# A change to a kernel

A Trainium2 kernel in Tile. Each change is traced through the code before it is run; then its result is given, and at the end why.

## The inputs

From the reference program:

~~~python
D_MODEL = 1024
BATCH = 1
SEQ = 1024
DEPTH = 1
HEAD_DIM = 64
N_HEADS = 4
BRANCH_W = N_HEADS * HEAD_DIM
N_BRANCH = 4
Q_BLOCK = 128
CMP_BLOCK = 32
SEL_BLOCK = 64
SEL_TOPK = 16
NSA_WINDOW = 512
SWA_WINDOW = 128
SWA_KV_HEADS = 2
RET_CHUNK = 128
RMS_EPS = 1e-6
LN_EPS = 1e-5
NEG_INF = -1e30
TINY = 1e-30
FORCED_SCORE = 1e4
IN_WIDTHS = (
    BRANCH_W, 6 * HEAD_DIM, 3 * N_HEADS, BRANCH_W,
    BRANCH_W, SWA_KV_HEADS * HEAD_DIM, SWA_KV_HEADS * HEAD_DIM, BRANCH_W,
    BRANCH_W, BRANCH_W, BRANCH_W, BRANCH_W,
    BRANCH_W, BRANCH_W, BRANCH_W, BRANCH_W,
)
IN_W = sum(IN_WIDTHS)
IN_OFFSETS = tuple(int(v) for v in np.cumsum(IN_WIDTHS)[:-1])
D_MIX = D_MODEL
D_CONF = D_MIX // 4
D_ATT = D_MIX // 4
D_SC = D_MIX // 4
D_POOL = D_MIX - D_CONF - D_ATT - D_SC
N_ATT_HEADS = D_ATT // HEAD_DIM
CONF_KERNEL = 31
SC_KERNEL = 3
POOL_WINDOWS = (2, 4, 8, 16)
N_POOL_GROUPS = len(POOL_WINDOWS)
POOL_GROUP_DIM = D_POOL // N_POOL_GROUPS
D_FF = 4 * D_MODEL
def setup_inputs(seed=0):
    out = dict(first_inputs(seed))
    for name, value in second_inputs(seed + 1).items():
        if name != "x":
            out[name + "_2"] = value
    return out
def setup_inputs(seed=0):
    import zlib
    import numpy as np
    out = dict(_drawn_inputs(seed))
    spreads = {}
    factors = {'b_ada': 3.53,
     'norm_g': 3.641,
     'cmp_pos': 8.0,
     'sink': 200.0,
     'b_forget_2': 8.0,
     'conf_ln_g_2': 3.643,
     'conf_ln_b_2': 21.35,
     'pool_scale_2': 2.775,
     'g_ple_pre_2': 5.764}
    for name, (base, spread) in spreads.items():
        noise = np.random.default_rng([zlib.crc32(name.encode()), seed]).standard_normal(out[name].shape)
        drawn = base * np.exp(spread * noise) if base else spread * noise
        out[name] = jnp.asarray(drawn.astype(out[name].dtype))
    for name, factor in factors.items():
        out[name] = (out[name] * factor).astype(out[name].dtype)
    return out
~~~

## The kernel

This version passes the check below. Parts that the changes do not touch are left out, as marked.

~~~python
from contextlib import ExitStack
import numpy as np
import concourse.bass as bass
import concourse.tile as tile
from concourse import mybir
from concourse._compat import with_exitstack
F32 = mybir.dt.float32
F32R = mybir.dt.float32r
AF = mybir.ActivationFunctionType
ALU = mybir.AluOpType
AX = mybir.AxisListType
PSUM = bass.MemoryType.PSUM
DRAM = bass.MemoryType.DRAM
P = 128
S = 1024
D = 1024
NT = S // P
KC = D // P
NEG = -1e30
# ... lines 20 to 26 stand in the diff
    f = np.float32
    p = np.arange(P)[:, None]
    c = {}
    rel = p + 896 - np.arange(1024)[None, :]
    c["trel"] = np.where(rel >= 0, -rel, NEG)
    rel = p + 512 - np.arange(640)[None, :]
    c["wrel"] = np.where((rel >= 0) & (rel < 512), -rel, NEG)
    rel = p + 128 - np.arange(256)[None, :]
    b = np.where((rel >= 0) & (rel < 128), -rel, NEG)
    c["brel"], c["brel2"] = b[:, :128], b[:, 128:]
    t = (np.arange(NT)[None, :, None] * P + p[:, :, None])
    dist = t - (np.arange(32)[None, None, :] * 32 + 31)
    c["crel"] = np.where(dist >= 0, -dist, NEG).reshape(P, 256)
    lg = np.log(f(1.0) - np.asarray(2.0 ** (-5.0 - np.arange(4)), f)).astype(f)
    i = np.arange(P)
    diff = (i[None, :] - i[:, None]).astype(f)
    c["dm"] = np.concatenate([np.where(diff >= 0, np.exp(lg[h] * np.maximum(diff, 0)), 0) for h in range(4)], 1)
    xi = np.exp(lg[:, None] * (i + 1)[None, :].astype(f)).astype(f)
    c["xi"] = np.concatenate([np.repeat(xi[2 * q:2 * q + 2], 64, axis=0) for q in range(2)], 1)
    zeta = np.exp(lg[:, None] * (P - 1 - i)[None, :].astype(f)).astype(f)
    c["zeta"] = np.repeat(zeta.T, 64, axis=1)
    c["ident"] = np.eye(P)
    c["causal"] = np.where(p >= np.arange(P)[None, :], 0.0, NEG)
    c["nsl"] = np.tile(-np.asarray(SLOPES), (P, 1))
    c["isl"] = np.tile(1.0 / np.asarray(SLOPES), (P, 1))
    c["valid"] = (p >= 31).astype(f)
    gch = np.exp(lg * f(P)).astype(f)
    c["gch"] = np.stack([np.repeat(gch[2 * q:2 * q + 2], 64) for q in range(2)], 1)
    w = np.stack([np.repeat(np.asarray([2, 4]), 64), np.repeat(np.asarray([8, 16]), 64)], 1)
    c["invw"] = 1.0 / w
    c["icnt"] = np.concatenate([1.0 / np.minimum(np.arange(16)[None, :] + 1, w[:, q:q + 1]) for q in range(2)], 1)
    c["neg1"] = np.full((P, 2), -1.0)
    out = []
    for names in (_C1, _C2):
        a = np.concatenate([np.asarray(c[n], f) for n, _ in names], axis=1)
        assert a.shape == (P, sum(k for _, k in names))
        out.append(np.ascontiguousarray(a, f))
    return out
@with_exitstack
def hybrid_then_mix_kernel(ctx: ExitStack, tc, I, c1, c2, out, dbg=None, upto=99):
    nc = tc.nc
    ve, ac, po, pe, sy = nc.vector, nc.scalar, nc.gpsimd, nc.tensor, nc.sync
    dbg = dbg or {}
    main = ctx.enter_context(tc.tile_pool(name="main", bufs=1))
    ps = ctx.enter_context(tc.tile_pool(name="ps", bufs=1, space=PSUM))
    dram = ctx.enter_context(tc.tile_pool(name="dram", bufs=1, space=DRAM))
    NBLK, NW = _T["NBLK"], _T["NW"]
    uid = [0, 0]
    cur = [main]
    def nm(s):
        uid[0] += 1
        return f"{s}_{uid[0]}"
    def blk(dt=F32, shape=(P, 1024)):
        return main.tile(list(shape), dt, name=nm("blk"), tag="blk", bufs=NBLK)
    def tmp(tag, n, bufs=2, dt=F32):
        return cur[0].tile([P, n], dt, name=nm(tag), tag=tag, bufs=bufs)
    def small(n, tag="sm", bufs=12):
        return main.tile([P, n], F32, name=nm(tag), tag=f"{tag}{n}", bufs=bufs)
    def bank(tag, bufs):
        return ps.tile([P, 512], F32, name=nm(tag), tag=tag, bufs=bufs)
    def mmb():
        return bank("mm", _T["MM"])
    def stb():
        return bank("s", _T["SB"])
    def trb():
        return bank("t", _T["TB"])
    def obk():
        return bank("o", _T["OB"])
# ... lines 95 to 114 left out
    def copy(dst, src, eng, scale=None):
        if eng == "a":
# ... lines 117 to 120 left out
    def sub_lo(lo, x, hi, eng="v", scale=1.0):
        if eng == "p":
            po.tensor_tensor(lo, x, hi.bitcast(F32), op=ALU.subtract)
        else:
            ve.scalar_tensor_tensor(out=lo, in0=x, scalar=scale, in1=hi.bitcast(F32), op0=ALU.mult, op1=ALU.subtract)
    def const_tile(src, names, tag):
        n = sum(k for _, k in names)
# ... lines 128 to 134 left out
    class W:
        pass
    def split_w(w, raws, per, n, tag, bufs, hieng, loeng):
        for b, raw in raws:
            hi = main.tile([P, per, n], F32R, name=nm("wh"), tag=tag, bufs=bufs or NW)
            lo = main.tile([P, per, n], F32R, name=nm("wl"), tag=tag, bufs=bufs or NW)
            with stream(_T["STW"], -20000000):
              copy(hi[:], raw[:], pick("whi", hieng or _T["WHI"]))
              sub_lo(lo[:], raw[:], hi[:], pick("wlo", loeng or (_T["WLO2"] if uid[1] else _T["WLO"])))
            w.h[b] = hi
            w.l[b] = lo
    def load_w(srcs, n, kc=KC, per=None, tag="w", bufs=None, hieng=None, loeng=None, dma=None, order=None):
# ... lines 147 to 151 left out
        for i, b in enumerate(order):
            raw = main.tile([P, per, n], F32, name=nm("wr"), tag=tag, bufs=bufs or NW)
# ... lines 154 to 156 left out
            if len(raws) == _T["SG"] or i == len(order) - 1:
# ... lines 158 to 164 left out
    class A:
        def __init__(self, nk=KC):
            self.nk = nk
            self.h = [[None] * ((nk + 1) // 2) for _ in range(2)]
            self.l = [[None] * ((nk + 1) // 2) for _ in range(2)]
# ... lines 170 to 178 left out
    def mm3(dst, items):
        n = len(items)
        for i, (sh, sl, mh, ml) in enumerate(items):
            pe.matmul(dst, sh, mh, start=(i == 0), stop=False)
            pe.matmul(dst, sh, ml, start=False, stop=False)
            last = pe.matmul(dst, sl, mh, start=False, stop=(i == n - 1))
        return last
# ... lines 186 to 189 left out
    def conv_steps(n):
        for _ in range(n):
            if convs:
                if next(convs[0], "end") == "end":
                    convs.pop(0)
                elif _T["CALT"]:
                    convs.append(convs.pop(0))
    def product_done(last):
        conv_steps(_T["CPP"])
# ... lines 199 to 203 left out
        for e in due:
            pend.remove(e)
            with tc.issue_after(last.ins):
                e[1]()
    def gemm_T(dst, w, c0, a, half, ks=None):
        return mm3(dst, [(w.hi(k, c0, c0 + P), w.lo(k, c0, c0 + P), a.hi(k, half), a.lo(k, half))
                         for k in (ks or range(a.nk))])
    def gemm_N(dst, a, t, w, c0, c1, ks=None):
# ... lines 212 to 227 left out
    for _, ap, o, n in vecs:
# ... lines 229 to 236 left out
    for name, _, _, n in vecs:
        V[name] = cols[:, o:o + n]
        o += n
    def rstd_of(dst, ss, n, eps, m=1):
        ve.tensor_scalar(dst, ss, 1.0 / n, eps, op0=ALU.mult, op1=ALU.add)
        po.tensor_tensor(dst, dst, mhalf[:, :m], op=ALU.pow)
# ... lines 243 to 249 left out
    cur[0] = start.enter_context(tc.tile_pool(name="st", bufs=1))
    x = I["x"][0]
    prev = [None]
    def load(dst, src):
        if prev[0] is None:
            d = sy.dma_start(dst, src)
        else:
            with tc.issue_after(prev[0].ins):
# ... lines 258 to 262 left out
    def proj_load(half, dma):
        pin[half] = blk(F32, (P, 4, 256))
        dma(pin[half][:], I["p_2"][0, 0].rearrange("(t p) n -> p t n", p=P)[:, half * 4:half * 4 + 4, :])
        if not wproj:
            class Q:
                dma_start = staticmethod(dma)
            wproj.append(load_w([(kview(I["w_ple_proj_2"][0]), 0)], 1024, kc=2, dma=Q, **(dict(tag="blk", bufs=NBLK) if _T["PWT"] and dma is load else {})))
    def proj(half, early=False):
# ... lines 271 to 273 left out
        pT = A(2)
# ... lines 275 to 281 left out
        for t in range(4 * half, 4 * half + 4):
            if early:
                proj_rows[t] = blk()
            for n in range(2):
# ... lines 286 to 288 left out
                if early:
                    copy(proj_rows[t][:, cs], m[:], pick("pe", _T["PSE"]), 0.5)
# ... lines 291 to 296 left out
    hT = A()
# ... lines 298 to 324 left out
    def x_mod1(half, kp, j, src):
        k = 2 * kp + j
        a_, s_ = mod[:, 16 + k:17 + k], mod[:, k:k + 1]
        dst = xT[half, kp][:, j, :]
        ac.activation(hT.hi(k, half), src, AF.Identity, scale=a_, bias=s_)
        ve.tensor_scalar(dst, src, a_, s_, op0=ALU.mult, op1=ALU.add)
        sub_lo(hT.lo(k, half), dst, hT.hi(k, half), "vp"[j])
# ... lines 332 to 342 left out
    ve.scalar_tensor_tensor(out=sc[:], in0=sc[:], scalar=1.0, in1=V["c"], op0=ALU.add, op1=ALU.mult)
# ... lines 344 to 348 left out
    def ada(c0, n, new_u, new_w, dma, side=(), new_t=None):
# ... lines 350 to 352 left out
        for k in range(KC):
# ... lines 354 to 357 left out
            if k in side:
                t = u2 if k == min(side) else new_t()
                ac.activation(t, wk, AF.Copy, scale=sc[:, k:k + 1])
                if k > min(side):
                    po.tensor_tensor(u2, u2, t, op=ALU.add)
# ... lines 363 to 370 left out
    def ada_cols(c0):
        us = ada(c0, 256, st_tile("adau", 6, [256]), st_tile("wada", _T["WB"], [4, 256]), load, _T["PEA"], st_tile("adat", 2, [256]))
        c = slice(c0 // P, c0 // P + 2)
        for m in range(2):
            for j, u in enumerate(us):
                pe.matmul(aps[:, c.start + m:c.start + m + 1], u[:, m * P:(m + 1) * P], ones[:], start=(j == 0),
                          stop=(j == len(us) - 1), skip_group_check=True)
# ... lines 378 to 381 left out
    if _T["PSX"]:
        x_load(0)
    for hf in range(_T["PS"]):
        proj_load(hf, load)
    if not _T["PSX"]:
        x_load(0)
    for c in _T["PO"]:
        if c == "x":
            x_norm(0)
        elif c in "01" and int(c) < _T["PS"]:
            proj(int(c), True)
    first_w, first_b = [], [mmb(), mmb(), stb(), stb()]
    def first_load(b):
        for q in range(2):
            w = wcols(2700 + 256 * q, order=(b,), dma=InOrder, hieng="a", loeng=_T["LW"])
# ... lines 397 to 401 left out
    for kp in range(4):
        if kp in _T["FW"]:
            first_load(_T["FW"].index(kp))
        with stream(_T["STA"], -30000000):
            ada_cols(kp * 256)
        for c in _T["PO2"].get(kp, ""):
            if c == "x":
                x_norm(0)
            elif int(c) < _T["PS"]:
                proj(int(c), True)
        with stream(_T["STA"], -30000000):
            ada_cols(1024 + kp * 256)
            x_mod(0, [kp])
            if kp == 3 and _T["XN1"]:
                if _T["XL"] == 3:
                    x_load(1)
                x_norm(1)
        if kp + 10 in _T["FW"]:
            first_load(_T["FW"].index(kp + 10))
# ... lines 421 to 427 left out
        if kp == _T["XL"] and (kp < 3 or not _T["XN1"]):
# ... lines 429 to 449 left out
    def const_group(c0, names):
        t = cur[0].tile([P, 1024], F32, name=nm("cst"), tag="cst", bufs=2)
        n = sum(k for _, k in _C1 if _ in names)
# ... lines 453 to 462 left out
    def z_half(a, w, half, evac, ms=(0, 1)):
        for m in ms:
            b = mmb()
            last = gemm_T(b[:], w, m * P, a, half)
            with stream(_T["STE"], -10000000):
                evac(b, m, half)
            product_done(last)
# ... lines 470 to 476 left out
    class Y:
# ... lines 478 to 488 left out
        def gate(self, p):
# ... lines 490 to 493 left out
            def evac(b, m, half):
# ... lines 495 to 498 left out
                po.tensor_tensor(y, y, t[:], op=ALU.mult)
# ... lines 500 to 504 left out
    def fill(n=1):
        for _ in range(n):
            if fillers:
                fillers.pop(0)()
    pre_d, pre_todo = {}, [(b, g) for b in _T["PREO"] for g in range(4)]
    def pre(n=1):
        for b_, g in pre_todo[:n]:
            wm = kview(I["w_merge"][0, b_])
            w = load_w([(wm[:, :, g * 256:(g + 1) * 256], 0)], 256)
            for half in range(2):
                for m in range(2):
                    b = mmb()
                    last = gemm_T(b[:], w, m * P, hT, half)
                    with stream(_T["STE"], -10000000):
# ... lines 519 to 523 left out
                    product_done(last)
        del pre_todo[:n]
    def branch_d():
        qT, kT = [blk(), blk()], [blk(), blk()]
        for half in range(2):
            if half:
                if not _T["XN1"]:
                    x_norm(1)
                start.close()
                cur[0] = att1.enter_context(tc.tile_pool(name="att1", bufs=1))
                if _T["AG"] == 0:
# ... lines 535 to 549 left out
        ve.tensor_scalar(g2, g2, 0.5, 0.5, op0=ALU.mult, op1=ALU.add)
        const_group(2176, ("dm", "xi", "zeta"))
        if _T["AG"] == 1:
# ... lines 553 to 559 left out
        po.memset(Rt[:], 0.0)
        Rb = [[Rt[:, 2 * p + q, :] for q in range(2)] for p in range(2)]
        for n in range(NT):
# ... lines 563 to 566 left out
            for hh in range(2):
# ... lines 568 to 571 left out
                sT = cur[0].tile([P, 256], F32, name=nm("Pm"), tag="Pm", bufs=_T["PM"])
# ... lines 573 to 575 left out
            if n:
                qx = cur[0].tile([P, 256], F32, name=nm("qx"), tag="kz", bufs=2)
                for p in range(2):
                    (po if _T["QXP"] else ve).tensor_tensor(qx[:, p * P:(p + 1) * P], qT[p][:, cs], C1["xi"][:, p * P:(p + 1) * P], op=ALU.mult)
# ... lines 580 to 611 left out
            po.tensor_tensor(rs[:], rs[:], mhalf[:, :4], op=ALU.pow)
            yt = cur[0].tile([P, 256], F32, name=nm("Pm"), tag="Pm", bufs=_T["PM"])
            for h in range(4):
                ve.tensor_scalar(yt[:, h * 64:(h + 1) * 64], ops[:, h * 64:(h + 1) * 64], mv[:, h, 0:1], rs[:, h:h + 1],
                                 op0=ALU.subtract, op1=ALU.mult)
# ... lines 617 to 621 left out
            for c in _T["FD"].get(n, ""):
                dict(g=pre, p=lambda: proj(0), P=lambda: proj(1), a=ada_gate, b=ada_gate_sum)[c]()
# ... lines 624 to 632 left out
    def k_tiles():
        kh, kl = [blk(F32R), blk(F32R)], [blk(F32R), blk(F32R)]
        for hh in range(2):
            po.memset(kl[hh][64 - hh * 64:128 - hh * 64, :].bitcast(F32), 0.0)
# ... lines 637 to 650 left out
    def scores(qs, kh, kl, i, lo, diag=None):
        n = i - lo + 1
        for c0 in range(0, n, 4):
# ... lines 654 to 658 left out
            last = diag is not None and c0 + w // P == n
            pe.matmul(b[:, :w], qs[:, qc], kl[:, ks], start=False, stop=not last)
            if last:
                pe.matmul(b[:, w - P:w], diag[0][:], diag[1][:], start=False, stop=True)
            yield b, c0 * P, w
    def pv(dst, Pm, n, lo, v, start=True, stop=True):
        for c0 in range(0, n, 4):
# ... lines 666 to 669 left out
            PT = cur[0].tile([P, 4, 2, P], F32R, name=nm("PT"), tag="PT", bufs=_T["PTB"])
            t3 = tp[:, :w * P].rearrange("p (j q) -> p j q", q=P)
            copy(PT[:, :w, 0, :], t3, pick("pt", _T["PTH"]))
# ... lines 673 to 676 left out
    def join(dst, o_):
# ... lines 678 to 683 left out
        po.tensor_tensor(dst, dst, u[:], op=ALU.add)
    def softmax_pair(i, lo, qs, kh, kl, bias, slopes, heads, sink=None, weight=None, diag=None, new=None, norm=None):
# ... lines 686 to 689 left out
        for hh in range(2):
            Pm = new() if new else cur[0].tile([P, 1024], F32, name=nm("Pm"), tag="Pm", bufs=_T["PM"])
# ... lines 692 to 715 left out
        for hh in range(2):
            copy(Ps[hh][:, :n * P], Ps[hh][:, :n * P], pick("norm", norm or _T["NORM"]), rd[:, hh:hh + 1])
# ... lines 718 to 749 left out
    def attend(y, setup, tile_of, works):
# ... lines 751 to 753 left out
        todo = dict(m=fill, g=pre, q=q, z=lambda: y.gate(len(y.h)))
        for p in range(2):
            y.pair()
            for i in range(NT):
                with stream(_T["ST1"], -1000000):
# ... lines 759 to 764 left out
    def branch_b():
# ... lines 766 to 769 left out
        kd = [(blk(F32R), blk(F32R)) for _ in range(2)]
# ... lines 771 to 780 left out
        def tile_of(p, i, qs):
# ... lines 782 to 787 left out
            for hh in range(2):
                pv(o_[:, hh * 256:(hh + 1) * 256], Ps[hh], i - lo + 1, lo, v.at(p))
            y.put(p, i, o_)
        return attend(y, lambda p: q_pair(908, p), tile_of, _T["FB"])
    def branch_a():
# ... lines 793 to 827 left out
        ve.scalar_tensor_tensor(out=h2, in0=t[:64, :64], scalar=1.0, in1=hid[0:64, :64], op0=ALU.add, op1=ALU.mult)
# ... lines 829 to 857 left out
        def tile_of(p, i, qs):
# ... lines 859 to 892 left out
            Pw = softmax_pair(i, lo, qs, [kw[0]] * 2, [kw[1]] * 2,
                               [C1["wrel"][:, (4 - (i - lo)) * P:]] * 2, nsl, hd, weight=gw(2), new=blk if _T["PWB"] else None)
            for hh in range(2):
# ... lines 896 to 898 left out
                pv(dst, Ps[hh], i + 1, 0, v.at(0), start=False, stop=False)
                pv(dst, Pw[hh], i - lo + 1, lo, v.at(1), start=False)
            y.put(p, i, o_)
        return attend(y, lambda p: q_pair(0, p), tile_of, _T["FA"])
    def branch_c():
# ... lines 904 to 920 left out
        def tile_of(p, i, ops):
# ... lines 922 to 924 left out
            for hh in range(2):
                f = cur[0].tile([P, 1024], F32, name=nm("Pm"), tag="Pm", bufs=_T["PM"])
                be = cur[0].tile([P, 1024], F32, name=nm("Pm"), tag="Pm", bufs=_T["PM"])
# ... lines 928 to 930 left out
                for tl, fv in ((f, 1.0), (be, 0.0)):
                    po.affine_select(out=tl[:, n - P:n], in_=tl[:, n - P:n], pattern=[[-1, P]], compare_op=ALU.is_gt,
# ... lines 933 to 935 left out
                (ve if hh else po).tensor_tensor(be[:, :n - 1], be[:, :n - 1], f[:, 1:n], op=ALU.mult)
                pv(o_[:, hh * 256:(hh + 1) * 256], be, i + 1, 0, v[0].at(2 * p + hh))
            y.put(p, i, o_)
        return attend(y, setup, tile_of, _T["FC"])
    acc_d = [[[dram.tile([P, 512], F32, name=f"acc{b}_{m}_{q}", tag=f"acc{b}_{m}_{q}", bufs=1) for q in range(2)]
              for m in range(KC)] for b in range(3)]
    gT = A()
    def merge(bi, y, step):
# ... lines 944 to 946 left out
        def group(g):
# ... lines 948 to 952 left out
            for half in range(2):
                for m in range(2):
# ... lines 955 to 961 left out
                    else:
                        gp = mmb()
                        gemm_T(gp[:], w, m * P, hT, half)
                        with stream(_T["STE"], -10000000):
# ... lines 966 to 968 left out
                    with stream(_T["STE"], -10000000):
                        if step == 0:
                            ve.scalar_tensor_tensor(out=acc[:], in0=t[:], scalar=1.0, in1=bp[:], op0=ALU.add, op1=ALU.mult)
                        else:
                            ve.scalar_tensor_tensor(out=t[:], in0=t[:], scalar=1.0, in1=bp[:], op0=ALU.add, op1=ALU.mult)
                            po.tensor_tensor(acc[:], t[:], acc[:], op=ALU.add)
# ... lines 975 to 982 left out
            fillers.append(lambda g=g: group(g))
    gate = main.tile([P, 8, 12], F32, name="agate", tag="agate", bufs=1)
    yd = branch_d()
    if _T["AG"] == 2:
        ada_gate()
    if "b" not in str(_T["FD"]):
        ada_gate_sum()
    for pq in range(2):
        for hf in range(2):
            dump(f"yd_{pq}_{hf}", yd.hi(pq, hf).bitcast(F32))
    if upto <= 1:
        return
    merge(3, yd, 0)
    ya = branch_a()
    fill(4)
    for pq in range(2):
        for hf in range(2):
            dump(f"ya_{pq}_{hf}", ya.hi(pq, hf).bitcast(F32))
    if upto <= 3:
        return
    merge(0, ya, 1)
    yc = branch_c()
    fill(4)
    for pq in range(2):
        for hf in range(2):
            dump(f"yc_{pq}_{hf}", yc.hi(pq, hf).bitcast(F32))
    merge(2, yc, 2)
    yb = branch_b()
    fill(4)
    merge(1, yb, 3)
    fill(4)
    for k in range(8):
        for hf in range(2):
            dump(f"mg_{k}_{hf}", gT.hi(k, hf).bitcast(F32))
    if upto <= 4:
        return
    att1.close()
# ... lines 1020 to 1031 stand in the diff
            for kp in (2 * g, 2 * g + 1):
                src = tp[:, (kp - 2 * g) * 256:(kp - 2 * g) * 256 + 256].rearrange("p (k t) -> p k t", k=2)
                copy(dst.h[half][kp][:, :, o:o + P], src, "a")
                sub_lo(dst.l[half][kp][:, :, o:o + P], src, dst.h[half][kp][:, :, o:o + P], "v")
    def ot(n=1024, bufs=3, tag="ot"):
        return cur[0].tile([P, n], F32, name=nm(tag), tag=f"{tag}{n}", bufs=bufs)
    def pre_norm(src, gb, scr):
        ss = small(1)
        sumsq(ss[:], src, scr)
        r = small(1)
        rstd_of(r[:], ss[:], D, 1e-6)
        ve.scalar_tensor_tensor(out=scr, in0=src, scalar=r[:, 0:1], in1=gb, op0=ALU.mult, op1=ALU.mult)
        return scr
    def half_w(w_ap, n, in_blk, order=None):
        return load_w([(w_ap[:, :, n * 512:(n + 1) * 512], 0)], 512, order=order, **(dict(tag="blk", bufs=NBLK) if in_blk else {}))
    def out_phase(a, w, evac0, finish, ks=None, early=()):
        for t in range(NT):
            for n in range(t in early, 2):
                m = mmb()
                last = gemm_N(m[:], a, t, w[n], 0, 512, ks)
                evac0(t, n, m)
                product_done(last)
            finish(t)
    hT2 = A()
    xt, xns = {}, {}
    ph = ctx.enter_context(ExitStack())
    cur[0] = ph.enter_context(tc.tile_pool(name="out1", bufs=1))
    ssq = [cur[0].tile([P, 2], F32, name=f"ssq{t}", tag=f"ssq{t}", bufs=1) for t in range(NT)]
    row = {}
    def bcast(ap):
        t = ot(1024, 3, "gb")
        ac.dma_start(t[:], ap)
        return t
    gb = bcast(gate_d[:])
    fg = bcast(I["final_g"].rearrange("(o n) -> o n", o=1).to_broadcast([P, 1024]))
    gp = bcast(I["g_mix_pre_2"].to_broadcast([P, 1024]))
    def evac_out1(t, n, m):
        cs = slice(n * 512, (n + 1) * 512)
# ... lines 1070 to 1075 left out
        po.tensor_tensor(r, xt[t][:, cs], r, op=ALU.add)
        sumsq(ssq[t][:, n:n + 1], r, xt[t][:, cs])
    def finish_out1(t):
# ... lines 1079 to 1082 left out
        X = row[t]
        ve.scalar_tensor_tensor(out=X[:], in0=X[:], scalar=r[:, 0:1], in1=fg[:], op0=ALU.mult, op1=ALU.mult)
# ... lines 1085 to 1087 left out
        xn = pre_norm(X[:], gp[:], ot(1024, 2, "xn")[:])
        later(3, lambda: to_T(hT2, t, xn))
# ... lines 1090 to 1092 left out
    mix = A()
# ... lines 1094 to 1133 left out
    us, accs = [], [blk(), blk()]
    def conv(m, half):
        for l in range(31):
            tap(accs[m], us[m], l, dwc[:, m, 30 - l:31 - l], l == 0, half * 512, half * 512 + 512)
            yield
    first, conf_evac = [], []
    for m in range(2):
        u, w, evac = conf_group(m)
        us.append(u)
# ... lines 1143 to 1148 left out
    ph.close()
    if upto <= 5:
        return
    ph = ctx.enter_context(ExitStack())
    cur[0] = ph.enter_context(tc.tile_pool(name="att2", bufs=1))
# ... lines 1154 to 1169 left out
    ve.scalar_tensor_tensor(out=fe[:], in0=f2, scalar=-1.0, in1=f2, op0=ALU.mult, op1=ALU.min)
    ac.activation(fe[:], fe[:], AF.Exp)
    ac.activation(fe[:], fe[:], AF.Ln, bias=1.0)
    ve.scalar_tensor_tensor(out=f2, in0=f2, scalar=0.0, in1=fe[:], op0=ALU.min, op1=ALU.subtract)
    cF, lf, on = [cur[0].tile([4, 1024], F32, name=nm("Pm"), tag="Pm", bufs=_T["PM"]) for _ in range(3)]
    po.memset(on[:], 1.0)
# ... lines 1176 to 1180 left out
    ve.tensor_tensor_scan(out=cF[:], data0=on[:], data1=lf[:], initial=0.0, op0=ALU.mult, op1=ALU.add)
# ... lines 1182 to 1192 left out
    def attention(p):
# ... lines 1194 to 1196 left out
        for i in range(NT):
            with stream(_T["ST2"], -100000):
                o_ = obk()
                Ps = softmax_pair(i, 0, qs, kh, kl, bias, C2["neg1"], [1.0, 1.0], diag=(identR, causR),
                                  norm=_T["NORM2"], new=blk if 8 * p + i >= _T["PB"] else None)
                for hh in range(2):
                    pv(o_[:, hh * 256:(hh + 1) * 256], Ps[hh], i + 1, 0, vF.at(2 * p + hh))
                join(y32[2 + p][:, i * P:(i + 1) * P], o_)
            yield
    def conf_rest():
        wp = W()
        raw = main.tile([P, 2, 256], F32, name=nm("wr"), tag="w", bufs=NW)
        hi, lo = [cur[0].tile([P, 2, 256], F32R, name=nm("wp"), tag="wp", bufs=2) for _ in range(2)]
# ... lines 1210 to 1214 left out
        sa = A(2)
        for half in range(2):
            sa.alloc(half, 0)
            vv = blk(F32, (P, 2, 512))
            for q in range(4):
# ... lines 1220 to 1229 left out
                po.tensor_tensor(r[:], r[:], mhalf[:, :1], op=ALU.pow)
                xc = tmp("xc", 256)
                ve.tensor_scalar(xc[:], tp[:, :256], mv[:, 0:1], r[:, 0:1], op0=ALU.subtract, op1=ALU.mult)
# ... lines 1233 to 1239 left out
            for m in range(2):
# ... lines 1241 to 1244 left out
                sub_lo(sa.lo(m, half), vv[:, m, :], sa.hi(m, half), _T["CLO"])
# ... lines 1246 to 1253 left out
    def split_mix(k, halves=(0, 1)):
        for half in halves:
# ... lines 1256 to 1258 left out
            sub_lo(mix.lo(k, half), y32[k][:, cs], mix.hi(k, half), "pv"[half])
# ... lines 1260 to 1275 left out
    def pooling():
        bd = cur[0].tile([P, 2, P], F32, name="bd", tag="bd", bufs=1)
        po.memset(bd[:], 0.0)
# ... lines 1279 to 1281 left out
        gs = [blk(), blk()]
        z_group(hT2, wcols2(2052), lambda b, m, half: copy(gs[m][:, half * 512:(half + 1) * 512], b[:], "a"))
        for m in range(2):
            g = gs[m]
            s0, s1 = g, blk()
            steps = (1, 2) if m == 0 else (1, 2, 4, 8)
            def shift_add(eng, dst, src, l, r=slice(0, P)):
                eng.tensor_tensor(dst[r, l:], src[r, :S - l], src[r, l:], op=ALU.add)
                copy(dst[r, :l], src[r, :l], "v")
            s2 = blk()
            shift_add(po, s1, g, 1)
            if m == 0:
                lo_, hi_ = slice(0, 64), slice(64, 128)
                shift_add(po, s2, s1, 2, hi_)
                ve.tensor_copy(s2[lo_, :], s1[lo_, :])
                fin, fre = s2, s1
            else:
                lo_, hi_ = slice(0, 64), slice(64, 128)
                shift_add(po, s2, s1, 2)
                shift_add(po, s1, s2, 4)
                shift_add(po, s2, s1, 8, hi_)
                ve.tensor_copy(s2[lo_, :], s1[lo_, :])
                fin, fre = s2, s1
            ve.scalar_tensor_tensor(out=fre[:, 16:], in0=fin[:, 16:], scalar=C2["invw"][:, m:m + 1], in1=g[:, 16:],
                                    op0=ALU.mult, op1=ALU.subtract)
# ... lines 1307 to 1332 left out
    steps = dict(A=attention(0), B=attention(1), c=conf_rest(), e=out_early())
    works = dict(g=load_gains, s0=lambda: short_conv(0), s1=lambda: short_conv(1), t=lambda: conv_steps(140), q=second_qk, p=pooling)
# ... lines 1335 to 1341 left out
    w_half, ks_o = [None, None], [2 * b + j for b in _T["KS"] for j in range(2)]
# ... lines 1343 to 1345 left out
    def out_weights():
        w_half[0] = half_w(w_o, 0, False, _T["KS"])
    works["w"] = out_weights
    for n in _T["WORK"].split():
        for _ in range(int(n[1:]) if n[0] in "ABce" and n[1:] else 1):
            works[n[0] if n[0] in steps else n]()
        conv_steps(_T["CS"] if n[0] in "A" else 0)
    for k in range(8):
        for hf in range(2):
            dump(f"{('conf', 'att', 'sc', 'pool')[k // 2]}_{k % 2}_{hf}", mix.hi(k, hf).bitcast(F32))
    ph.close()
    uid[1] = 0
    if upto <= 6:
        return
    hn = A()
    mlp = ctx.enter_context(ExitStack())
    keep = mlp.enter_context(tc.tile_pool(name="keep", bufs=1))
    ph = ctx.enter_context(ExitStack())
    cur[0] = ph.enter_context(tc.tile_pool(name="out2", bufs=1))
# ... lines 1365 to 1375 left out
    def finish_out2(t):
# ... lines 1377 to 1380 left out
        X = xt[t]
# ... lines 1382 to 1386 left out
        xn = pre_norm(X[:], gpre[:], ot(1024, 2, "xn")[:])
        xns[t] = xn
        if t < NT - 2:
            sy.dma_start(xn_d[t][:], xn)
        if t < 4:
            later(3, lambda: to_T(hn, t, xn))
    out_phase(mix, [w_half[0] or half_w(w_o, 0, False, _T["KS"]), half_w(w_o, 1, True, _T["KS"])], evac_out2, finish_out2,
# ... lines 1394 to 1396 left out
    mlp_o = {i: [dram.tile([P, 2, 512], F32, name=f"s{i}_{q}", tag=f"s{i}_{q}", bufs=1) for q in range(NG // 2)]
             for i in ("a11", "a12", "a22", "s1", "s2", "s3", "s4")}
    def chunks(hi, lo):
        return lambda k: (hi[k // 2][:, k % 2, :], lo[k // 2][:, k % 2, :])
    def product(dst, w, x, first):
        for k in range(4):
# ... lines 1403 to 1405 left out
            last = pe.matmul(dst, wl, xh, start=False, stop=k == 3, skip_group_check=True)
        return last
    def t_pair(t):
        o = t * P
        if t + 4 < NT - 2:
            xb = main.tile([P, 1024], F32, name=nm("wr"), tag="w", bufs=NW)
# ... lines 1412 to 1417 left out
        k1, k2 = slice(0, 512), slice(512, 1024)
        ve.tensor_tensor(d[:, k1], xb[:, k1], xa[:, k1], op=ALU.subtract)
        ve.tensor_tensor(e[:, k1], xb[:, k2], d[:, k1], op=ALU.subtract)
        ve.tensor_tensor(d[:, k2], xb[:, k2], xb[:, k1], op=ALU.subtract)
        ve.tensor_tensor(e[:, k2], xa[:, k2], e[:, k1], op=ALU.subtract)
        for name, src in (("t1", d[:, k1]), ("b22", xb[:, k2]), ("t2", e[:, k1]), ("t3", d[:, k2]), ("t4", e[:, k2])):
            if name not in parts:
                parts[name] = [[blk(F32R, (P, 2, 512)) for _ in range(2)] for _ in range(2)]
            hi, lo = parts[name]
            tp = trb()
            for q in range(4):
                transpose(tp[:, q * P:(q + 1) * P], src[:, q * P:(q + 1) * P], ident)
            for kp in range(2):
                s3 = tp[:, kp * 256:kp * 256 + 256].rearrange("p (k t) -> p k t", k=2)
                copy(hi[kp][:, :, o:o + P], s3, "a")
                sub_lo(lo[kp][:, :, o:o + P], s3, hi[kp][:, :, o:o + P], "v")
            yield
    parts = {}
    def right(name):
        if name in ("b11", "b21"):
            k0 = 4 * (name == "b21")
            return lambda k: (hn.hi(k0 + k, 0), hn.lo(k0 + k, 0))
        return chunks(*parts[name])
    def up_p1(pa, a, wa):
        last = product(a[:], lambda k: wa(k), right("b11"), True)
        copy(pa[:, 0], a[:], "a")
        product_done(last)
    def relu2(x):
        ac.activation(x, x, AF.Square)
    def up_p2(pa, a, wa):
        last = product(a[:], lambda k: wa(4 + k), right("b21"), False)
        ac.activation(pa[:, 1], a[:], AF.Relu)
        relu2(pa[:, 1])
        product_done(last)
    def up_tile():
        return keep.tile([P, 2, 512], F32, name=nm("pa"), tag="pa", bufs=4)
    units = (u for t in range(4) for u in t_pair(t))
# ... lines 1455 to 1460 stand in the diff
        up_p1(pa, a, wa)
        sy.dma_start(p1_d[g][:], pa[:, 0])
        next(units, None)
        up_p2(pa, a, wa)
# ... lines 1465 to 1476 stand in the diff
        return main.tile([P] + list(shape), dt, name=nm("wh"), tag="w", bufs=NW)
    def us_tile():
        return cur[0].tile([P, 512], F32, name=nm("us"), tag="us", bufs=6)
    def up_group(g, hook):
        rf = cur[0].tile([P, 8, 256], F32, name=nm("wu"), tag="wu", bufs=2)
        for fh in range(2):
            c0 = fh * 2048 + g * P
            sy.dma_start(rf[:, :, fh * P:(fh + 1) * P], w_up[:, :, c0:c0 + P])
        a11, a12, a21, a22 = rf[:, :4, :P], rf[:, 4:, :P], rf[:, :4, P:], rf[:, 4:, P:]
        f23, f14 = wslot((2, 4, P), F32), wslot((2, 4, P), F32)
        ve.tensor_tensor(f14[:, 0], a21, a22, op=ALU.add)
        ve.tensor_tensor(f23[:, 0], f14[:, 0], a11, op=ALU.subtract)
        ve.tensor_tensor(f23[:, 1], a11, a21, op=ALU.subtract)
        ve.tensor_tensor(f14[:, 1], a12, f23[:, 0], op=ALU.subtract)
        led = g in LED
        pa = up_tile()
        if led:
            sy.dma_start(pa[:, 0], p1_d[g][:])
            sy.dma_start(pa[:, 1], mlp_o["a11"][g // 2][:, g % 2, :])
        else:
            ha, la = wslot((8, P)), wslot((8, P))
            copy(ha[:], rf[:, :, :P], "a")
            sub_lo(la[:], rf[:, :, :P], ha[:])
            wa = lambda k: (ha[:, k], la[:, k])
            a = mmb()
            up_p1(pa, a, wa)
        h23, s23 = wslot((2, 4, P)), wslot((2, 4, P))
        copy(h23[:], f23[:], "a")
        sub_lo(s23[:], f23[:], h23[:])
        h14, s14 = wslot((2, 4, P)), wslot((2, 4, P))
        b, c = stb(), trb()
        ub = blk(F32, (P, 2, 512))
        def p6():
            last = product(b[:], lambda k: (h23[:, 0, k], s23[:, 0, k]), right("t2"), True)
            with tc.issue_after(ve.tensor_tensor(ub[:, 0], b[:], pa[:, 0], op=ALU.add).ins):
                hook()
            product_done(last)
        def p7():
            last = product(b[:], lambda k: (h23[:, 1, k], s23[:, 1, k]), right("t3"), False)
            ve.tensor_tensor(ub[:, 1], b[:], pa[:, 0], op=ALU.add)
            product_done(last)
        def p5():
            copy(h14[:], f14[:], "a")
            sub_lo(s14[:], f14[:], h14[:])
            last = product(c[:], lambda k: (h14[:, 0, k], s14[:, 0, k]), right("t1"), True)
            if led:
                q5 = us_tile()
                copy(q5[:], c[:], "a")
            else:
                ve.tensor_tensor(ub[:, 1], c[:], ub[:, 1], op=ALU.add)
            product_done(last)
            return q5 if led else None
        def p4():
            h22 = wslot((2, 4, P))
            copy(h22[:, 0], a22, "a")
            sub_lo(h22[:, 1], a22, h22[:, 0])
            last = product(b[:], lambda k: (h22[:, 0, k], h22[:, 1, k]), right("t4"), False)
            ve.tensor_tensor(pa[:, 0], b[:], pa[:, 0], op=ALU.add)
            product_done(last)
        def p3():
            last = product(c[:], lambda k: (h14[:, 1, k], s14[:, 1, k]), right("b22"), False)
            ve.tensor_tensor(ub[:, 0], c[:], ub[:, 0], op=ALU.add)
            product_done(last)
        p6()
        if led:
            q5 = p5()
            p7()
            ve.tensor_tensor(ub[:, 1], q5[:], ub[:, 1], op=ALU.add)
            p3()
            p4()
        else:
            up_p2(pa, a, wa)
            sy.dma_start(mlp_o["a11"][g // 2][:, g % 2, :], pa[:, 1])
            p7()
            p5()
            p4()
            p3()
        for x_ in (ub[:, 1], pa[:, 0], ub[:, 0]):
# ... lines 1555 to 1564 stand in the diff
    raws, left = {}, {}
    def load_raws(stage, fh, nh):
        for q in range(4):
            t = blk(F32, (P, 2, 512))
            k0 = fh * 16 + stage * 8 + 2 * q
            sy.dma_start(t[:], w_down[:, k0:k0 + 2, nh * 512:(nh + 1) * 512])
            raws[stage, fh, nh, q] = t
    def load_left(stage, name, q):
        if (stage, name, q) not in left:
            left[stage, name, q] = blk(F32, (P, 2, 512))
            sy.dma_start(left[stage, name, q][:], mlp_o[name][stage * 4 + q][:])
        return left.pop((stage, name, q)) if q is not None else None
    def first_left(name):
        for q in range(4):
            t = load_left(0, name, q)
            left[0, name, q] = t
    led, rest = list(LED), list(range(LED[0]))
    seq = []
    while rest:
        seq.append(rest.pop(0))
# ... lines 1585 to 1592 stand in the diff
    mlp.close()
    ph = ctx.enter_context(ExitStack())
    cur[0] = ph.enter_context(tc.tile_pool(name="mlp", bufs=1))
    def ple_weights(n):
        src, w = kview(I["w_ple_gate_2"][0])[:, :, n * 512:(n + 1) * 512], W()
        w.h, w.l = {}, {}
        for b in range(4):
            raw = blk(F32, (P, 2, 512))
            sy.dma_start(raw[:], src[:, 2 * b:2 * b + 2, :])
            w.h[b], w.l[b] = [blk(F32R, (P, 2, 512)) if n else wslot((2, 512)) for _ in range(2)]
            copy(w.h[b][:], raw[:], "a")
            sub_lo(w.l[b][:], raw[:], w.h[b][:])
        w.hi = lambda k, c0, c1: w.h[k // 2][:, k % 2, c0:c1]
        w.lo = lambda k, c0, c1: w.l[k // 2][:, k % 2, c0:c1]
        return w
    def bcast2(ap):
        t = blk()
        ac.dma_start(t[:], ap)
        return t
    acc = [ot(1024, 8, "acc") for _ in range(NT)]
    hg = A()
    gains = {}
    def finish_mlp(t):
        if not gains:
            gains["post"] = bcast2(I["g_mlp_post_2"].to_broadcast([P, 1024]))
            gains["pre"] = bcast2(I["g_ple_pre_2"].to_broadcast([P, 1024]))
        X = blk()
        sy.dma_start(X[:], h2_d[t][:])
        ss = small(1)
        sumsq(ss[:], acc[t][:], ot(1024, 1, "scr")[:])
        r = small(1)
        rstd_of(r[:], ss[:], D, 1e-6)
        ve.scalar_tensor_tensor(out=acc[t][:], in0=acc[t][:], scalar=r[:, 0:1], in1=gains["post"][:], op0=ALU.mult, op1=ALU.mult)
        ve.tensor_tensor(acc[t][:], acc[t][:], X[:], op=ALU.add)
        if "h3" in dbg:
            sy.dma_start(dbg["h3"][t * P:(t + 1) * P, :], acc[t][:])
        return pre_norm(acc[t][:], gains["pre"][:], X[:])
    n1, n2 = slice(0, 512), slice(512, 1024)
    order = (("a11", "b11"), ("s2", "t2"), ("s3", "t3"), ("a22", "t4"), ("s1", "t1"), ("s4", "b22"), ("a12", "b21"))
    def add(dst, a, b, op=ALU.add):
        ve.tensor_tensor(dst, a, b, op=op)
    def evac_down(stage, i, b, j):
        lo_, hi_ = acc[j], acc[j + 4]
        c11, c12, c21, c22 = lo_[:, n1], lo_[:, n2], hi_[:, n1], hi_[:, n2]
        if stage == 0:
            if i == 0:
                copy(c11, b, "a")
            elif i == 1:
                add(c12, b, c11)
            elif i == 2:
                add(c22, b, c12)
            elif i == 3:
                add(c21, b, c22)
            elif i == 4:
                add(c22, b, c22)
                add(c12, b, c12)
            elif i == 5:
                add(c12, b, c12)
            else:
                add(c11, b, c11)
            return
        if i == 0:
            run[j] = cur[0].tile([P, 512], F32, name=nm("run"), tag="run", bufs=4)
            copy(run[j][:], b, "a")
            add(c11, b, c11)
        elif i == 1:
            add(run[j][:], b, run[j][:])
            add(c12, run[j][:], c12)
        elif i == 2:
            add(run[j][:], b, run[j][:])
            add(c22, run[j][:], c22)
            add(c21, run[j][:], c21)
        elif i == 3:
            add(c21, b, c21)
        elif i == 4:
            add(c22, b, c22)
            add(c12, b, c12)
        elif i == 5:
# ... lines 1671 to 1692 stand in the diff
                    ts["t4", q] = ts["t2", q]
                T = {"b11": b11, "b22": b22, "b21": b21}.get(tn) or ts[tn, q]
                S_ = load_left(stage, sn, q)
                sh, sl, th, tl = (wslot((2, 512)) for _ in range(4))
                copy(sh[:], S_[:], "a")
                copy(th[:], T[:], "a")
                sub_lo(sl[:], S_[:], sh[:])
                sub_lo(tl[:], T[:], th[:])
                for c in range(2):
                    first, stop = q == 0 and c == 0, q == 3 and c == 1
                    for j in range(4):
                        ts_ = slice(j * P, (j + 1) * P)
                        d = banks[j][:]
# ... lines 1706 to 1713 stand in the diff
            if stage == 1 and i == 4:
                for t in range(4, 8):
                    xn4[t] = finish_mlp(t)
    w_ple[0] = ple_weights(0)
    for t in range(4):
        xn = finish_mlp(t)
        later(4 + 2 * t, lambda t=t, xn=xn: to_T(hg, t, xn))
    lpost = bcast2(I["g_ple_post_2"].to_broadcast([P, 1024]))
    ssq = [cur[0].tile([P, 3], F32, name=f"sst{t}", tag=f"sst{t}", bufs=1) for t in range(NT)]
    last_t = 3
    row, xt = {}, {}
    pieces = lambda t: [(0, 512), (512, 768), (768, 1024)] if t == last_t else [(0, 512), (512, 1024)]
    def evac_ple(t, j, c0, c1, m):
        cs = slice(c0, c1)
        if t not in row:
            row[t] = blk()
            xt[t] = blk()
            sy.dma_start(xt[t][:], proj_d[t][:])
        r = row[t][:, cs]
        e = xt[t][:, cs]
        ac.activation(r, m, AF.Tanh, scale=0.5)
        ve.scalar_tensor_tensor(out=r, in0=r, scalar=1.0, in1=e, op0=ALU.add, op1=ALU.mult)
        sumsq(ssq[t][:, j:j + 1], r, e)
        (po if _T["PLP"][j] == "p" else ve).tensor_tensor(r, r, lpost[:, cs], op=ALU.mult)
    def finish_ple(t):
        n = len(pieces(t))
        s_ = small(1)
        ve.tensor_tensor(s_[:], ssq[t][:, 0:1], ssq[t][:, 1:2], op=ALU.add)
        if n == 3:
            ve.tensor_tensor(s_[:], s_[:], ssq[t][:, 2:3], op=ALU.add)
        r = small(1)
        rstd_of(r[:], s_[:], D, 1e-6)
        for c0 in (0, 512):
            cs = slice(c0, c0 + 512)
            rw = row[t][:, cs]
            ve.scalar_tensor_tensor(out=rw, in0=rw, scalar=r[:, 0:1], in1=acc[t][:, cs], op0=ALU.mult, op1=ALU.add)
            sy.dma_start(out[t * P:(t + 1) * P, cs], rw)
# ... lines 1751 to 1753 left out
    for t, j in todo:
        c0, c1 = pieces(t)[j]
        m = mmb()
        last = gemm_N(m[:, :c1 - c0], hg, t, w_ple[c0 // 512], c0 % 512, c0 % 512 + c1 - c0)
        evac_ple(t, j, c0, c1, m[:, :c1 - c0])
        product_done(last)
# ... lines 1760 to 1762 left out
    ph.close()
# ... lines 1764 to 1782 left out
~~~

## The check

Each version is built for the chip and then run in the instruction-level simulator with its race detector on. The run must end, and the outputs must be finite and agree with the reference within bounds. A version can fail by a data race, a semaphore race, a deadlock, NaN or inf, wrong values, a read of memory that it has not written, or a refusal by the build. The simulator fills memory that was never written with NaN and refuses most reads of bytes that still belong to an earlier tile. Tile gives a tile its slot at its first write; tiles of one tag take their slots in the order in which the code first writes them, while other ready work may be reordered; a deadlock over slots is found when the kernel is built.

## Change 1, to the kernel above

~~~diff
--- before.py
+++ after.py
@@ -20,7 +20,7 @@
 LOW = -3e38
 SLOPES = [2.0 ** -2, 2.0 ** -4, 2.0 ** -6, 2.0 ** -8]
 QS = 0.125
-_T = dict(STA='s', XN1=0, PWT=1, PO='0x1', PO2={}, PS=2, PSX=0, PSE='a', PB=99, PEA=(0, 1, 4), WB=8, XL=3, CLO='p', STE=None, STW=None, ST1='b', ST2='b', PLP='pvv', WLO2='p', QXP=1, LW='vp', LEAD=8, FD={0: 'g', 1: 'b', 6: 'g'}, FW=(0, 2), AG=0, PREO=(0, 2, 1), PMB=0, PWB=1, PM=3, SG=2, FA={(0, 2): 'g', (0, 3): 'mmm', (0, 7): 'qm', (1, 0): 'gg', (1, 6): 'gz'}, FB={(0, 3): 'm', (0, 7): 'qm', (1, 3): 'm', (1, 5): 'z', (1, 7): 'm'}, FC={(0, 3): 'mm', (0, 7): 'q', (1, 3): 'zm', (1, 6): 'm'}, NORM='v', NORM2='v', CS=8, MM=2, SB=2, TB=3, OB=1, WHI='aaav', WLO='pv', PTH='a', NW=9, NBLK=31, PTB=2, XN=1, AS=(2, 4, 6, 7), CPP=2, CALT=1, WORK='s0 A A A A A A A A s1 q t B c B B c c B p w B 5 6b c c c 4 0a 1a g 6a 7 3a 2 e e c c c B e B c B 1b e 0b 3b', KS=(2, 0, 3, 1))
+_T = dict(STA='s', XN1=0, PWT=1, PO='0x1', PO2={}, PS=2, PSX=0, PSE='a', PB=99, PEA=(0, 1, 4), WB=8, XL=3, CLO='p', STE=None, STW=None, ST1='b', ST2='b', PLP='pvv', WLO2='p', QXP=1, LW='vp', LEAD=10, FD={0: 'g', 1: 'b', 6: 'g'}, FW=(0, 2), AG=0, PREO=(0, 2, 1), PMB=0, PWB=1, PM=3, SG=2, FA={(0, 2): 'g', (0, 3): 'mmm', (0, 7): 'qm', (1, 0): 'gg', (1, 6): 'gz'}, FB={(0, 3): 'm', (0, 7): 'qm', (1, 3): 'm', (1, 5): 'z', (1, 7): 'm'}, FC={(0, 3): 'mm', (0, 7): 'q', (1, 3): 'zm', (1, 6): 'm'}, NORM='v', NORM2='v', CS=8, MM=2, SB=2, TB=3, OB=1, WHI='aaav', WLO='pv', PTH='a', NW=9, NBLK=31, PTB=2, XN=1, AS=(2, 4, 6, 7), CPP=2, CALT=1, WORK='s0 A A A A A A A A s1 q t B c B B c c B p w B 5 6b c c c 4 0a 1a g 6a 7 3a 2 e e c c c B e B c B 1b e 0b 3b', KS=(2, 0, 3, 1))
 _C1 = [("trel", 1024), ("wrel", 640), ("crel", 256), ("brel", 128), ("brel2", 128), ("dm", 512), ("xi", 256), ("zeta", 256)]
 _C2 = [("ident", 128), ("causal", 128), ("nsl", 4), ("isl", 4), ("valid", 1), ("gch", 2), ("invw", 2), ("icnt", 32), ("neg1", 2)]
 def _shape_constants():
@@ -1020,12 +1020,12 @@
     xn_d = [dram.tile([P, 1024], F32, name=f"xn_{t}", tag=f"xn_{t}", bufs=1) for t in range(NT)]
     x2_d = [dram.tile([P, 1024], F32, name=f"x2_{t}", tag=f"x2_{t}", bufs=1) for t in range(NT)]
     h2_d = [dram.tile([P, 1024], F32, name=f"h2_{t}", tag=f"h2_{t}", bufs=1) for t in range(NT)]
-    def to_T(dst, t, xn):
+    def to_T(dst, t, xn, gs=(0, 1)):
         half, o = t // 4, (t % 4) * P
         if t % 4 == 0:
             for kp in range(4):
                 dst.alloc(half, kp)
-        for g in range(2):
+        for g in gs:
             tp = trb()
             for q in range(4):
                 transpose(tp[:, q * P:(q + 1) * P], xn[:, (4 * g + q) * P:(4 * g + q + 1) * P], ident)
@@ -1455,6 +1455,10 @@
     LED = range(NG - _T["LEAD"], NG)
     p1_d = {g: dram.tile([P, 512], F32, name=f"p1_{g}", tag=f"p1_{g}", bufs=1) for g in LED}
     for g in LED:
+        if g == LED[-2]:
+            for _ in units:
+                pass
+            ph.close()
         w = load_w([(w_up[:, :, g * P:(g + 1) * P], 0)], P)
         pa, a = up_tile(), mmb()
         wa = lambda k, w=w: (w.hi(k, 0, P), w.lo(k, 0, P))
@@ -1465,12 +1469,7 @@
         sy.dma_start(mlp_o["a11"][g // 2][:, g % 2, :], pa[:, 1])
         for _ in range(2):
             next(units, None)
-    for _ in units:
-        pass
     assert not pend
-    ph.close()
-    if upto <= 7:
-        return
     ph = ctx.enter_context(ExitStack())
     cur[0] = ph.enter_context(tc.tile_pool(name="up", bufs=1))
     def wslot(shape, dt=F32R):
@@ -1555,10 +1554,11 @@
             ac.activation(x_, x_, AF.Relu)
             relu2(x_)
         us = [us_tile() for _ in range(3)]
-        po.tensor_tensor(us[0][:], ub[:, 0], ub[:, 1], op=ALU.add)
-        po.tensor_tensor(us[1][:], us[0][:], pa[:, 1], op=ALU.subtract)
-        po.tensor_tensor(us[2][:], pa[:, 0], us[1][:], op=ALU.subtract)
-        po.tensor_tensor(ub[:, 0], pa[:, 1], ub[:, 0], op=ALU.subtract)
+        eng = ve if g == seq[-1] else po
+        eng.tensor_tensor(us[0][:], ub[:, 0], ub[:, 1], op=ALU.add)
+        eng.tensor_tensor(us[1][:], us[0][:], pa[:, 1], op=ALU.subtract)
+        eng.tensor_tensor(us[2][:], pa[:, 0], us[1][:], op=ALU.subtract)
+        eng.tensor_tensor(ub[:, 0], pa[:, 1], ub[:, 0], op=ALU.subtract)
         for name, src in (("a22", ub[:, 1]), ("s1", us[0][:]), ("s2", us[1][:]), ("a12", pa[:, 0]),
                           ("s4", us[2][:]), ("s3", ub[:, 0])):
             sy.dma_start(mlp_o[name][g // 2][:, g % 2, :], src)
@@ -1585,8 +1585,8 @@
         if len(led) > 3:
             seq.append(led.pop(0))
     seq += led
-    hooks = {led[0]: lambda: load_raws(0, 0, 0), led[1]: lambda: load_raws(0, 0, 1),
-             led[2]: lambda: (first_left("a11"), load_raws(0, 1, 1), first_left("s2"), load_raws(0, 1, 0))}
+    hooks = {led[-3]: lambda: load_raws(0, 0, 0), led[-2]: lambda: load_raws(0, 0, 1),
+             led[-1]: lambda: (first_left("a11"), load_raws(0, 1, 1), first_left("s2"), load_raws(0, 1, 0))}
     for g in seq:
         up_group(g, hooks.get(g, lambda: None))
     ph.close()
@@ -1671,22 +1671,23 @@
             add(c12, b, c12)
         else:
             add(c11, b, c11)
-    run, xn4 = {}, {}
+    run, xn4, behind = {}, {}, {}
     for stage in range(2):
         ts = {}
         for i, (sn, tn) in enumerate(order):
             if stage == 0 and i >= 3:
                 load_raws(1, *((0, 0), (0, 1), (1, 1), (1, 0))[i - 3])
-            if stage == 1 and i == 6:
+            if stage == 1 and i == 4:
                 w_ple = [None, ple_weights(1)]
             banks = [mmb(), mmb(), stb(), stb()] if i % 2 == 0 else [trb(), trb(), trb(), obk()]
             for q in range(4):
                 b11, b12, b22, b21 = (raws[(stage,) + k + (q,)] for k in ((0, 0), (0, 1), (1, 1), (1, 0)))
                 if i == 1:
                     t1, t2 = blk(F32, (P, 2, 512)), blk(F32, (P, 2, 512))
-                    add(t1[:], b12[:], b11[:], ALU.subtract)
-                    add(t2[:], b22[:], t1[:], ALU.subtract)
-                    add(b12[:], b22[:], b12[:], ALU.subtract)
+                    with tc.issue_after(behind[q].ins):
+                        add(t1[:], b12[:], b11[:], ALU.subtract)
+                        add(t2[:], b22[:], t1[:], ALU.subtract)
+                        add(b12[:], b22[:], b12[:], ALU.subtract)
                     ts["t1", q], ts["t2", q], ts["t3", q] = t1, t2, b12
                 elif i == 3:
                     add(ts["t2", q][:], b21[:], ts["t2", q][:], ALU.subtract)
@@ -1706,8 +1707,10 @@
                         pe.matmul(d, sh[:, c, ts_], th[:, c, :], start=first, stop=False)
                         pe.matmul(d, sh[:, c, ts_], tl[:, c, :], start=False, stop=False)
                         last = pe.matmul(d, sl[:, c, ts_], th[:, c, :], start=False, stop=stop)
-                if xn4 and i == 6:
-                    to_T(hg, 4 + q, xn4[4 + q])
+                    if xn4 and i == 6:
+                        with tc.issue_after(last.ins):
+                            to_T(hg, 4 + q, xn4[4 + q], (c,))
+                behind[q] = last
             for j in range(4):
                 evac_down(stage, i, banks[j][:], j)
             product_done(last)
~~~

### Trace

1. The hunks, in order.
   - `LEAD` goes from 8 to 10, so `LED`, `p1_d`, `rest` and `seq` change.
   - `to_T` gains `gs=(0, 1)`; it touches tag "t" banks and the `dst` halves.
   - At `g == LED[-2]` the loop drains `units` and closes `ph` (pool "out2").
   - The later drain, close and `upto <= 7` return go.
   - Four subtractions and additions of the last group move from `po` to `ve`.
   - Hooks are keyed `led[-3]`, `led[-2]`, `led[-1]`.
   - `behind` is added; `ple_weights(1)` moves from `i == 6` to `i == 4` of stage 1; `issue_after` wraps the t1/t2/t3 arithmetic; `to_T` for t = 4..7 is split over `c`.

2. `LEAD=10`. `mlp_o` holds `NG // 2` tiles, indexed by `stage * 4 + q` up to 7, so NG is 16. `LED` becomes 6..15 and `rest` 0..5. The `seq` loop gives 0,6,1,7,2,8,3,9,4,10,5,11. On every trip `len(led) > 3` holds: the sixth test sees 5 left (11..15). What remains is 12,13,14,15, and it is appended. All 16 groups appear once. A led group reads `p1_d[g]` and its half of `mlp_o["a11"][g // 2]`; both are written in the first loop for 6..15. Groups 0..5 write their own a11 in the non-led path. Nothing is read unwritten.

3. Hooks. After the pops `led` is [12,13,14,15]. Would `led[0]` style keys have mattered? The new keys are 13, 14, 15, again the last three groups. Before, the tail was also 13,14,15, so the "blk" demand there keeps its shape: parts take 5 × 4 = 20 slots, and raws 4 + 4 come in at 13 and 14 beside `ub`. That is about 30 of 31. The 16 further tiles of group 15's hook wait for parts that finish within group 15, whose `ub` is requested before its hook. `hn` half 0 is last read by `up_p2` of non-led group 5, earlier than 13. No cycle.

4. Slots of tag "w". A led group takes f14, f23, h23, s23, h14, s14, h22 (7); a non-led group takes 9 with `ha`, `la`. Each tile is last read by its own group's products, so first-write order over 9 slots moves forward. Runs of led groups and alternations are handled by the same order.

5. Early `ph.close()` at g = 14. Does any unit remain that reads out2 tiles? `t_pair` yields five times for four t: 20 units. Each LED trip consumes 1 + 2 = 3. Groups 6..13 are eight trips, 24 calls, so the generator is empty by g = 14, and `for _ in units: pass` covers the case anyway. Does anything afterwards use the closed `cur[0]`? `load_w` takes `main`, `up_tile` takes `keep`, `mmb` takes `ps`. A deferred `to_T` reading an out2 `xn` would be dangerous. Those are `later(3, ...)` for t < 4 only, during the `out_phase`, which runs products up to t = 7. They expire long before, and `assert not pend` stays. The new "up" pool opens after the loop; Tile orders its reuse of those bytes behind the released readers. Closed.

6. The last group's arithmetic on `ve`. Operands `ub`, `pa`, `us` are SBUF fp32 tiles at partition 0, so the two-input operation is legal on VectorE. `seq` is bound before `up_group` is first called. Input order within the chain us[0], us[1], us[2], ub[:, 0] is unchanged; the last one overwrites `ub[:, 0]` after us[0] read it. Tile tracks it.

7. `behind`. At i = 0, `behind[q] = last` is set for q = 0..3 in each stage, after the `c` and `j` loops. At i = 1 `behind[q].ins` therefore names the i = 0 matmul of the same q. Could the edge make a cycle? The three `add` instructions depend on raws, and i = 0's matmul depends only on `b11` and a11. The edge points backward in code. `issue_after` adds edges on the named instruction's own engine, so for VectorE work behind a TensorE instruction it may add none. Data dependencies carry correctness either way.

8. `ple_weights(1)` at stage 1, i = 4. "blk" live then, once i = 3 is finished: t1 (4), b22 (4), b21 (4) = 12. b11 died at i = 1, t3 at i = 2, t4 at i = 3. The weights add 8 kept tiles and passing raws. At the end of i = 4, `gains` adds 2 and X adds 4: 26 with t1 still counted. At i = 6 t1 and b22 are gone: 4 + 8 + 6 = 18, plus at most 8 if `hg` half 1 is in "blk": 26, leaving 5 for the S tiles. Every wait is on a reader earlier in code. `w_ple[0]` is assigned later, after `w_ple` exists. Closed.

9. The split `to_T`. For q = 0, t = 4 it is called with `(0,)` and then `(1,)`, and `t % 4 == 0` holds both times. So `dst.alloc(1, kp)` runs twice for kp = 0..3. If `alloc` replaced tiles, g = 0's columns 0:128 of kp 0 and 1 would be left in dropped tiles, and `gemm_N` at t = 4 would read unwritten bytes. The body of `alloc` is left out. The printed lines bear on it: `__init__` fills the lists with None, and `split_mix(k, ...)` writes one k at a time into `mix.hi(k, half)`, two k sharing one kp tile. `WORK` has '5' ahead of '4' and '0a' ahead of '1a'. One tile must survive both members of a pair, in either order, so an allocation on every call would already destroy half of `mix`, and an even-k condition would fail for 5 before 4. This points to an allocation made only when the entry is None. The suspicion closes by inference, not by a seen line.

10. Coverage and banks of the split. c = 0 writes kp 0,1 and c = 1 writes kp 2,3, for t = 4..7: complete. At i = 6 the accumulators are two "mm" and two "s" banks; transposes go to "t" banks, free after i = 5's evacuation. The Trainium skill (PSUM) limits the accumulate-bit clearing to the bank written, so the open groups are not disturbed. `acc[4..7]` is final at i = 4 (c21 at 3, c22 at 4), before `finish_mlp`. `issue_after(last.ins)` holds transposes behind an earlier matmul on TensorE: no cycle.

11. Weighing. The only place that could break is the repeated `alloc` at t = 4, which would give a read of unwritten bytes. The use of `mix` with pairs in both orders indicates that it keeps an existing tile. The early pool close, the slot counts and the group order close on printed lines. The version is expected to pass.

Verdict before the run: it passes the check (chance of passing: 87 in 100).

### Result

The version passed the check. It also gave the right result on a Trainium2 chip.

## Why change 1 passed

A near version deadlocked:

~~~text
DeadlockException: Deadlock detected!
Tile s_3271_17447 (needed by I-17465, InstMatmult from kernel.py::1707) is waiting for a slot of tag 's' of pool 'ps' (bufs=2); all of that tag's slots are held by s_3252_17337, s_3270_17446.
Tile wh_3277_17481 (needed by I-17486, InstTensorScalarPtr from kernel.py::125) is waiting for a slot of tag 'w' of pool 'main' (bufs=9); all of that tag's slots are held by wh_3248_17331, wh_3249_17332, wh_3256_17396, wh_3272_17448, wh_3273_17449, wh_3274_17450, wh_3275_17451, wh_3276_17480, wh_3278_17482.
[cut]
~~~

From that version to this one:

~~~diff
--- before.py
+++ after.py
@@ -1586,6 +1586,6 @@
             seq.append(led.pop(0))
     seq += led
-    hooks = {led[0]: lambda: load_raws(0, 0, 0), led[1]: lambda: load_raws(0, 0, 1),
-             led[2]: lambda: (first_left("a11"), load_raws(0, 1, 1), first_left("s2"), load_raws(0, 1, 0))}
+    hooks = {led[-3]: lambda: load_raws(0, 0, 0), led[-2]: lambda: load_raws(0, 0, 1),
+             led[-1]: lambda: (first_left("a11"), load_raws(0, 1, 1), first_left("s2"), load_raws(0, 1, 0))}
     for g in seq:
         up_group(g, hooks.get(g, lambda: None))
~~~

The risk is "blk" slots (`NBLK=31`) at the end of the up groups. With `LEAD=10`, `LED` is 6..15 and `rest` 0..5, so the loop pops six led groups and leaves `led` = [12, 13, 14, 15]. `LEAD=8` left [13, 14, 15], where `led[0]`, `led[1]`, `led[2]` were already the last three.

In the near version the hooks therefore fire in groups 12, 13 and 14. They load 4, 4 and 16 tiles, 24 in all, while the 20 tiles of `parts` are still needed by group 15: 44 against 31. Group 15's `ub` is written after those loads, so its slot queues behind tiles that wait for `parts`. The 8 tiles of t3 and t4 in `parts` wait for group 15's products p7 and p4, whose bank `b` must first be emptied into `ub`; with the 24 loads they are already 32 against 31.

The message fits. `kernel.py::1707` is the down phase's `pe.matmul(d, sh[:, c, ts_], th[:, c, :], ...)`, lacking an "s" bank; one held bank, `s_3252_17337`, is likely group 15's `b`. The message is cut, and its printed part does not show the "blk" wait.

`led[-1]` puts the 16 loads in group 15, after `ve.tensor_tensor(ub[:, 0], b[:], pa[:, 0], op=ALU.add)` has written its `ub`. The slot rules are those stated under "The check"; the counts come from the code.

The trace in hindsight. Step 3 decided it: hooks in 13, 14 and 15, with the last `ub` ahead of the 16 further loads. Step 2 supplied the remainder [12, 13, 14, 15]. Step 3 asked whether the old keys mattered but did not run them; that would have shown the near version's cycle. One sentence of step 4 is false: `f14` and `f23` are last read by `sub_lo`, not by the group's products, though its conclusion stands. Step 9 rested on the left-out body of `alloc`; the result settles that calling it twice for t = 4 does no harm. Step 5's expiry of the deferred `to_T` rested on left-out lines of `later`, and step 8's placing of `hg` in "blk" was a guess. The pass also closes the slot doubts of steps 4 and 8 for this build.

To carry over. When a constant changes how many items a loop pops from a list, recompute what remains before trusting positional indices into it. Then check that prefetches into a shared tag come after the first write of the last tile whose consumer frees the slots they wait for.
